# A change to a kernel

A Trainium2 kernel in raw Bass. Each change is traced through the code before it is run; then its result is given, and at the end why.

## The inputs

From the reference program:

~~~python
D_MODEL = 1024
BATCH = 1
SEQ = 512
DEPTH = 2
HEAD_DIM = 64
N_GROUP_HEADS = 4
GROUP_WIDTH = N_GROUP_HEADS * HEAD_DIM
MIX_WIDTH = 4 * GROUP_WIDTH
MLA_Q_RANK = 256
MLA_KV_RANK = 128
MLA_NOPE = 64
MLA_ROPE = 32
MLA_V = 64
SWA_KV_HEADS = 2
SWA_WINDOW = 128
IDX_HEADS = 8
IDX_DIM = 32
DSA_TOPK = 256
FOX_HEADS = 4
D_FF = 4 * D_MODEL
ROPE_THETA = 10000.0
Q_BLOCK = 128
EPS = 1e-6
IN_SPLITS = (
    MLA_Q_RANK, MLA_KV_RANK, MLA_ROPE,
    GROUP_WIDTH, SWA_KV_HEADS * HEAD_DIM, SWA_KV_HEADS * HEAD_DIM,
    GROUP_WIDTH, GROUP_WIDTH, GROUP_WIDTH, IDX_HEADS * IDX_DIM, IDX_DIM, IDX_HEADS,
    GROUP_WIDTH, GROUP_WIDTH, GROUP_WIDTH, FOX_HEADS,
)
IN_WIDTH = sum(IN_SPLITS)
DEPTH_2 = 1
HEADS_PER_GROUP = 8
ATTN_GROUPS = ((128, 1), (512, 4), (2048, 16))
N_GROUPS = len(ATTN_GROUPS)
N_ATTN_HEADS = N_GROUPS * HEADS_PER_GROUP
ATTN_WIDTH = HEADS_PER_GROUP * HEAD_DIM
QKV_WIDTH = N_GROUPS * 3 * ATTN_WIDTH
BLOCK = 128
POOL_WINDOWS = (2, 4, 8, 16)
def setup_inputs(seed=0):
    out = dict(first_inputs(seed))
    for name, value in second_inputs(seed + 1).items():
        if name != "x":
            out[name + "_2"] = value
    return out
def setup_inputs(seed=0):
    import zlib
    import numpy as np
    out = dict(_drawn_inputs(seed))
    spreads = {}
    factors = {'mla_q_norm': 8.0,
     'mla_kv_norm': 6.039,
     'swa_sinks': 8.0,
     'fox_b_f': 2.867,
     'norm_g_2': 3.683,
     'b_ada_2': 8.0,
     'pool_scale_2': 3.308}
    for name, (base, spread) in spreads.items():
        noise = np.random.default_rng([zlib.crc32(name.encode()), seed]).standard_normal(out[name].shape)
        drawn = base * np.exp(spread * noise) if base else spread * noise
        out[name] = __import__('jax').numpy.asarray(drawn.astype(out[name].dtype))
    for name, factor in factors.items():
        out[name] = (out[name] * factor).astype(out[name].dtype)
    return out
~~~

## The kernel

This version passes the check below. Parts that the changes do not touch are left out, as marked.

~~~python
from contextlib import ExitStack
import itertools
import math
import numpy as np
import concourse.bass as bass
from concourse import mybir
F32 = mybir.dt.float32
F32R = mybir.dt.float32r
BF16 = mybir.dt.bfloat16
ALU = mybir.AluOpType
ACT = mybir.ActivationFunctionType
AX = mybir.AxisListType
P = 128
D_MODEL = 1024
SEQ = 512
DEPTH = 2
TT = SEQ // P
# ... lines 18 to 39 left out
HALF_K = KT // 2
RAW_SLOTS = 4
SPLIT_SLOTS = 2
JOB_IDX, JOB_A, JOB_B, JOB_C, JOB_D, JOB_V = range(6)
# ... lines 44 to 46 left out
FFN_JOB = OUT_JOB + 2
FFN_GROUPS = 4
UP_JOBS = 2
# ... lines 50 to 53 left out
NP = len(PRODUCTS)
P_A11, P_A12, P_S2, P_S1, P_S3, P_S4, P_A22 = range(NP)
# ... lines 56 to 60 left out
def ffn_pieces():
    order = [("U", 0, n) for n in range(4)]
    for g in range(FFN_GROUPS):
        more = g + 1 < FFN_GROUPS
# ... lines 65 to 105 left out
QK_NO, PT_NO, TAKER = number_turns()
# ... lines 107 to 130 left out
    at = {}
# ... lines 132 to 166 left out
    half = dim // 2
# ... lines 168 to 174 left out
    before = np.where(j > i, 0.0, NEG)
# ... lines 176 to 263 left out
        at = dict(zip(ROLES, (MORE_RAW, s[0], s[1], s[2], s[3])))
# ... lines 265 to 267 left out
        at = roles[-1]
# ... lines 269 to 289 left out
    counts, at = [0] * (RAW_SLOTS + 1), {}
    def add(key, slot, parts=1):
        counts[slot] += 16 * parts
        at[key] = counts[slot]
# ... lines 294 to 318 left out
        self.nc, self.at = nc, at
    def place(self, name, shape, dt=F32):
# ... lines 321 to 324 left out
        self.at = -(-self.at // LINE) * LINE
def build(nc, A, out):
    ctx = ExitStack()
    with ctx:
# ... lines 329 to 357 left out
        X = base.place("X", [P, TT, D_MODEL])
# ... lines 359 to 446 left out
        xn2 = room.place("xn2", [P, TT, D_MODEL])
# ... lines 448 to 461 left out
        def again(at, name, dt=F32, shape=(P, 4, SEQ)):
# ... lines 463 to 478 left out
        var2, root2, rstd2, newton2 = (room.place(n, [P, 2, TT]) for n in ("var2", "root2", "rstd2", "newton2"))
# ... lines 480 to 484 left out
        S = ctx.enter_context(nc.psum_tensor("S", [P, 4, 512], F32))
# ... lines 486 to 526 left out
        mod_filled, mod_taken, scaled_ready = sem("mod_filled"), sem("mod_taken"), sem("scaled_ready")
        half_squared, xn2_ready = sem("half_squared"), sem("xn2_ready")
# ... lines 529 to 541 left out
        def blocks_upto(a, l, g):
            return (l * FFN_GROUPS + g) * (1 if a in WHOLE else 2)
# ... lines 544 to 546 left out
        def wait_source(eng, l, piece, hh):
# ... lines 548 to 550 left out
            elif PRODUCTS[n][1][0] == "T":
                eng.wait_ge(sum_made[PRODUCTS[n][1]], 2 * (l * FFN_GROUPS + g) + hh + 1)
# ... lines 553 to 563 left out
        def wait_taken(eng, l, g, p, r=1):
            eng.wait_ge(sum_taken, 2 * product_no(l, g, p) + r + 1)
        def wait_raw_free(sp, l, slot_c):
            g = FFN_GROUPS - 1
            if slot_c == 1:
                wait_product_split(sp, l, g, P_S2)
                sp.wait_ge(sum_made["T1"], 2 * (l * FFN_GROUPS + g) + 2)
                sp.wait_ge(sum_made["T4"], 2 * (l * FFN_GROUPS + g) + 2)
            else:
                wait_product_split(sp, l, g, (P_S1, None, P_S3, P_A22)[slot_c])
# ... lines 574 to 601 left out
        def second_loads(sp):
            for job in range(OUT2 + 2):
                for half in range(2):
                    c = 2 * job + half
                    if c < RAW_SLOTS:
                        wait_raw_free(sp, DEPTH - 1, c)
                    else:
                        sp.wait_ge(low_ready, PIECE0 + c + 1)
# ... lines 610 to 616 stand in the diff
                    sp.dma_start(bias_near[:], skewed(0, B2_H, 0, 2 * P)).then_inc(bias_loaded, 16)
                    sp.wait_ge(mod_filled, 2)
                    sp.dma_start(pool_w, A["pool_w_2"][0].rearrange("g c e -> c g e")).then_inc(pool_w_loaded, 16)
                    sp.wait_ge(x_scaled, 1)
# ... lines 621 to 627 left out
            for t in range(TT):
                for half, ready in enumerate((left_ready, out_ready)):
                    at = slice(512 * half, 512 * half + 512)
                    sp.wait_ge(ready, t + 1)
                    sp.dma_start(out[0, P * t:P * t + P, at], X[:, t, at]).then_inc(out_saved, 16)
# ... lines 633 to 646 left out
            return v.rearrange("p (n w) -> p n w", w=P if g else 2 * P)
        SCALED_ORDER = [(0, 1), (1, 1), (2, 0), (3, 0), (0, 0), (1, 0), (2, 1), (3, 1)]
        def second_squares(act, first, end):
            for no, (t, half) in enumerate(SCALED_ORDER):
# ... lines 651 to 659 stand in the diff
                                   accum_out=halves[:, half, n, t:t + 1]).then_inc(half_squared, 1)
        def second_scalar(act, last_piece):
            def ahead(job, half):
                c = 2 * (job + 1) + half
                s = raw_slot(DEPTH, c)
                if job + 1 < OUT2 + 1:
                    act.wait_ge(raw_loaded[s], LOADED[DEPTH, c])
# ... lines 667 to 672 left out
                else:
                    act.wait_ge(half_used, DEPTH * LAYER_JOBS + job + 1 - (2 if job >= OUT2 else 0))
                act.activation(w_hi[:, c % SPLIT_SLOTS], raw[:, s], ACT.Copy).then_inc(high_ready, 1)
            second_squares(act, 6, 8)
            act.wait_ge(var_ready, DEPTH + 1)
# ... lines 678 to 687 left out
            def exponentials2(g, i):
# ... lines 689 to 691 left out
                for e in range(2):
                    part = own(g, by_tile(g, prob2[:, it % 2, e, :]), blocks)
                    for n in range(tiles):
                        h = 2 * (tile0 + n) + e
                        ins = act.activation(part[:, n, :], part[:, n, :], ACT.Exp,
# ... lines 697 to 705 left out
            def merge_exponentials(no):
                act.wait_ge(combine_max, no)
                act.activation(part_a[:], part_a[:], ACT.Exp)
                act.activation(part_b[:], part_b[:], ACT.Exp).then_inc(combine_exp, 1)
            def side2():
                for g in B2_GROUPS:
                    for before, now in host_order(g):
                        if before is not None:
                            take_odd(g, before)
                        if now is not None:
                            exponentials2(g, now)
                        yield
                        if before is not None:
# ... lines 719 to 759 left out
            def left_half(t):
                act.wait_ge(tail_rooted, t + 1)
                act.activation(X[:, t, 0:512], left_rows[:, t, :], ACT.Copy, scale=rstd[:, t:t + 1]).then_inc(left_ready, 1)
            for j in range(2):
                at = slice(512 * j, 512 * j + 512)
                for t in range(TT):
                    act.wait_ge(x_added, TT * j + t + 1)
                    act.activation(xn2[:, t, at], X[:, t, at], ACT.Square, scale=D_MODEL ** -0.5,
                                   accum_out=halves[:, j, 0, t:t + 1]).then_inc(half_squared, 1)
                    if j:
                        if t:
                            left_half(t - 1)
                        act.wait_ge(var_ready, DEPTH + 1 + t + 1)
                        act.activation(std[:, t:t + 1], var[:, t:t + 1], ACT.Sqrt).then_inc(std_ready, 1)
            left_half(TT - 1)
        def second_vector(dve, step, root, normal_rows):
# ... lines 776 to 779 left out
            def scaled_row(t):
                dve.wait_ge(std_ready, DEPTH + 1 + t + 1)
# ... lines 782 to 787 left out
                dve.scalar_tensor_tensor(X[:, t, 512:D_MODEL], X[:, t, 512:D_MODEL], r, gain_row[:, 512:D_MODEL],
                                         ALU.mult, ALU.mult).then_inc(out_ready, 1)
            def gate_weights():
                for half in range(2):
                    c = 2 * (OUT2 + 1) + half
                    s = raw_slot(DEPTH, c)
                    dve.wait_ge(raw_loaded[s], LOADED[DEPTH, c])
# ... lines 795 to 797 left out
            total = newton2[:]
            step.done(dve.tensor_tensor(total, halves[:, 0], halves[:, 1], ALU.add))
            dve.tensor_scalar(var2[:, 1, :], total[:, 1, :], 1.0 / D_MODEL, EPS, ALU.mult, ALU.add)
            step.done(dve.tensor_scalar(var2[:, 0, :], total[:, 0, :], 1.0 / D_MODEL, None, ALU.mult))
            step.done(dve.scalar_tensor_tensor(var2[:, 0, :], var2[:, 1, :], EPS, var2[:, 0, :], ALU.mult, ALU.add))
# ... lines 803 to 810 stand in the diff
                        at = slice(512 * n, 512 * n + 512)
                        ins = dve.tensor_tensor(gate_row[:, at], G[:, 2 + n, :], gate_row[:, at], ALU.add)
                    ins.then_inc(mod_taken, 1)
                if t == 0:
                    dve.wait_ge(mod_filled, 1)
                    step.done(dve.tensor_tensor(mod[:], G[:, 1, 0:2 * KT], mod_b[:], ALU.add))
# ... lines 817 to 822 stand in the diff
                                  ALU.subtract).then_inc(tr_drained, 1)
            def row_maxima(g, i):
                it = item_base(g) + i
                _, m, tile0, tiles, blocks = ITEMS2[g][i]
# ... lines 827 to 836 left out
                for e in range(2):
                    heads = slice(2 * tile0 + e, 2 * (tile0 + tiles) + e - 1, 2)
                    ins = dve.tensor_reduce(head_max[:, g, m, heads], own(g, by_tile(g, prob2[:, it % 2, e, :]), blocks),
                                            AX.X, ALU.max)
# ... lines 841 to 850 left out
            def take_output(g, i):
# ... lines 852 to 855 left out
                rows = sum_b if g == 2 else sum_a
                dve.tensor_copy(rows[:, m, 2 * HD * tile0:2 * HD * tile0 + n], S[:, 2 * (it % 2), 0:n]).then_inc(o_drained, 1)
# ... lines 858 to 860 left out
            def combine(no, m_a, d_a, m_b, d_b, last):
# ... lines 862 to 864 left out
                dve.wait_ge(combine_exp, no)
# ... lines 866 to 875 left out
                for rows, part in ((sum_a, part_a), (sum_b, part_b)):
                    for t in range(TT):
                        ins = dve.tensor_tensor(heads_of(rows[:, t, ov]), heads_of(rows[:, t, ov]),
                                                part[:, t, :].unsqueeze(2).broadcast_to([P, B2_H, HD]), ALU.mult)
# ... lines 880 to 883 left out
            for t in range(TT):
                ins = dve.scalar_tensor_tensor(X[:, t, :], X[:, t, :], rstd2[:, 1, t:t + 1], gain_row[:], ALU.mult, ALU.mult)
            ins.then_inc(x_scaled, 1)
            dve.wait_ge(bias_loaded, 3 * 16)
            for gn, g in enumerate(B2_GROUPS):
                for before, now in host_order(g):
                    if before is not None:
                        take_even(g, before)
                    if now is not None:
                        row_maxima(g, now)
                    if before is not None:
# ... lines 895 to 917 left out
            for g, w in enumerate(POOL_WINDOWS):
# ... lines 919 to 957 left out
            for j in range(2):
                at = slice(512 * j, 512 * j + 512)
                for t in range(TT):
                    dve.wait_ge(bank_filled, unit2(OUT2 + j) + t + 1)
                    if not j:
# ... lines 963 to 965 left out
                        dve.tensor_tensor(X[:, t, at], X[:, t, at], tmp, ALU.add).then_inc(x_added, 1)
                        dve.wait_ge(x_added, t + 1)
                        dve.tensor_tensor(left_rows[:, t, :], X[:, t, at], gain_row[:, at], ALU.mult)
                        continue
                    dve.tensor_tensor(X[:, t, at], X[:, t, at], G[:, t, :], ALU.add).then_inc(x_added, 1)
# ... lines 971 to 978 left out
        def second_tensor(pe, three, product, in_rows, in_columns, turn):
# ... lines 980 to 993 left out
            for t in range(TT):
                pe.wait_ge(xn2_ready, t + 1)
                for k in range(HALF_K):
                    ins = pe.transpose(S[:, k, P * t:P * t + P], xn2[:, t, P * k:P * k + P], ident)
                    if t == TT - 1:
                        ins.then_inc(tr_filled, 1)
            pe.wait_ge(mod_taken, 1)
            def column_ready(k):
                pe.wait_ge(tr_drained, TR2_NORM + k + 1 + PAIR_CREDIT)
# ... lines 1003 to 1008 stand in the diff
                _, m, tile0, tiles, blocks = ITEMS2[g][i]
                if it >= 2:
                    pe.wait_ge(o_drained, OV0 + it - 1 + PAIR_CREDIT)
                q = slice(P * m, P * m + P)
# ... lines 1013 to 1020 left out
            def give_probs(g, i):
# ... lines 1022 to 1024 left out
                for e, filled in enumerate((even2_filled, odd2_filled)):
# ... lines 1026 to 1046 left out
            def side2():
                for gn, g in enumerate(B2_GROUPS):
                    all_drained(QKV + 3 * gn + 3)
                    for before, now in host_order(g):
                        if before is not None:
                            give_probs(g, before)
                        if now is not None:
                            give_scores(g, now)
                        yield
                        if before is not None:
# ... lines 1057 to 1064 left out
            for gn, g in enumerate(B2_GROUPS):
                for s in range(3):
                    job = QKV + 3 * gn + s
                    rows = every_fourth(h_hi, h_lo) if g else in_rows(h_hi, h_lo)
                    product(unit2(job), piece2(job), rows if s == 2 else in_columns(h_hi, h_lo),
# ... lines 1070 to 1094 left out
            for e in range(2):
                for half, (hi, lo) in enumerate(((at_hi, at_lo), (pt_hi, pt_lo))):
# ... lines 1097 to 1141 left out
        def _(sp):
            def cols(w, l, half, c0, c1, k0=0):
                rows = slice((k0 + half * HALF_K) * P, (k0 + (half + 1) * HALF_K) * P)
                return w[bass.ds(l, 1), rows, c0:c1].rearrange("l (k p) n -> p (l k) n", p=P)
# ... lines 1146 to 1149 left out
            for l in range(DEPTH):
                number = l * LAYER_PIECES
                for c in range(FIRST_GROUP_PIECE):
# ... lines 1153 to 1167 left out
                    if c == 0 and l == 0:
                        for t in range(TT):
                            sp.dma_start(X[:, t, :], A["x"][0, P * t:P * t + P, :]).then_inc(x_loaded[t], 16)
# ... lines 1171 to 1211 left out
                def load_down(g, role):
                    rows = D_MODEL * g + 512 * (role in ("B21", "B22"))
                    n0 = 512 * (role in ("B11", "B21"))
                    slot = role_slot(l, g, role)
                    sp.dma_start(raw_at(slot), A["w_down"][l, rows:rows + 512, n0:n0 + 512].rearrange("(k p) n -> p k n", p=P)
                                 ).then_inc(raw_loaded[slot], 16)
                def load_modulation(count):
                    if l < DEPTH - 1:
# ... lines 1220 to 1240 left out
                for g in range(1, FFN_GROUPS):
                    sums = 2 * (l * FFN_GROUPS + g)
# ... lines 1243 to 1245 left out
                    wait_product_split(sp, l, g - 1, P_S3)
# ... lines 1247 to 1250 left out
                    wait_product_split(sp, l, g - 1, P_S4)
# ... lines 1252 to 1259 left out
                    wait_product_split(sp, l, g - 1, P_A22)
# ... lines 1261 to 1265 left out
                if l == DEPTH - 1:
# ... lines 1267 to 1270 left out
        def _(pool):
            pool.sem_inc(low_ready, RAW_SLOTS)
            def split_low(l, number, c, n=512):
                pool.wait_ge(high_ready, number + 1)
                for k in range(0, HALF_K, 2):
                    part = slice(k, k + 2)
                    ins = pool.tensor_tensor(w_lo[:, c % SPLIT_SLOTS, part, 0:n], raw[:, raw_slot(l, c), part, 0:n],
                                             w_hi[:, c % SPLIT_SLOTS, part, 0:n].bitcast(F32), ALU.subtract)
# ... lines 1279 to 1285 left out
            def scale_probs(i, done):
                pool.wait_ge(inv_ready, done + (NB + i + 1))
                part = prob[:, i % 2, :, 0:P * len(key_tiles(i))]
                inverse = inv_sum[:, i % 4, :].unsqueeze(2).broadcast_to([P, 2, part.shape[2]])
                pool.tensor_tensor(part, part, inverse, ALU.mult).then_inc(prob_scaled, 1)
            for l in range(DEPTH):
# ... lines 1292 to 1300 left out
                def up_low(g, n):
                    f = FFN_AT["U", g, n]
                    for hh in range(2):
                        part = slice(2 * hh, 2 * hh + 2)
                        pool.wait_ge(ffn_high, l * LAYER_HALVES + 2 * f + hh + 1)
                        pool.tensor_tensor(w_lo[:, f % SPLIT_SLOTS, part], raw_at(up_slot(l, g, n))[:, part],
                                           w_hi[:, f % SPLIT_SLOTS, part].bitcast(F32), ALU.subtract).then_inc(ups_low, 1)
                def weights_sum(g, name, minuend, place, t2_half):
                    for hh in range(2):
                        part = slice(2 * hh, 2 * hh + 2)
                        pool.wait_ge(sum_made["T2"], t2_half + hh + 1)
                        pool.tensor_tensor(raw_at(place)[:, part], raw_at(minuend)[:, part],
                                           raw_at(role_slot(l, g, "T2"))[:, part], ALU.subtract).then_inc(sum_made[name], 1)
                for g in range(FFN_GROUPS):
                    t2_half = 2 * (l * FFN_GROUPS + g)
# ... lines 1316 to 1320 left out
                        weights_sum(g, "T1", role_slot(l, g, "B22"), role_slot(l, g, "B11"), t2_half)
                    if g + 1 < FFN_GROUPS:
                        up_low(g + 1, 0)
                    if g + 1 < FFN_GROUPS:
                        wait_product_split(pool, l, g, P_S1)
# ... lines 1326 to 1331 stand in the diff
        @block.scalar
        def _(act):
            def split_high(l, c, jobs_before, n=512):
                s = raw_slot(l, c)
                act.wait_ge(raw_loaded[s], LOADED[l, c])
                if l and c < 2:
                    wait_summed(act, l - 1, FFN_GROUPS - 1, (P_S4, P_A22)[c])
# ... lines 1339 to 1343 left out
            def square_sum(t, first=0, end=D_MODEL, to=sumsq):
                return act.activation(junk[:, t, first:end], X[:, t, first:end], ACT.Square, accum_out=to[:, t:t + 1])
# ... lines 1346 to 1348 left out
            def high_T(gain, tr, first=0, end=KT):
                for k in range(first, end):
                    act.wait_ge(tr_filled, tr + (k + 1))
                    scale = 1.0 if gain is None else gain[:, k:k + 1]
# ... lines 1353 to 1361 left out
            for l in range(DEPTH):
# ... lines 1363 to 1365 left out
                def ahead(job, half):
                    if job == OUT_JOB + 1:
                        weight_high(half)
                        return
                    split_high(l, 2 * (job + 1) + half, jobs + (job + 1), A_W if job == JOB_IDX else 512)
                def weight_half(f, hh):
                    part = slice(2 * hh, 2 * hh + 2)
# ... lines 1373 to 1388 left out
                    act.activation(w_hi[:, f % SPLIT_SLOTS, part], piece_source(l, FFN_ORDER[f])[:, part], ACT.Copy
                                   ).then_inc(ffn_high, 1)
                def weight_high(f):
                    for hh in range(2):
                        weight_half(f, hh)
                def rows_out(job, t, parts):
# ... lines 1395 to 1397 left out
                    if job == JOB_A:
                        for n, (at, width) in enumerate(((0, 256), (256, 128))):
# ... lines 1400 to 1406 left out
                def rows_parts(job, t):
# ... lines 1408 to 1410 left out
                    rows = {JOB_IDX: rows_idx, JOB_B: rows_b, JOB_A: rows_a, JOB_V: rows_v, JOB_C: rows_c}[job]
                    return [(rows[:, t, :], G[:, t, 0:PROJ_N[job]])]
# ... lines 1413 to 1502 left out
                else:
                    high_T(gain1, tr + TR_NORM1, 0, HALF_K)
                    last_piece()
                    wait_taken(act, l - 1, FFN_GROUPS - 1, P_A22)
# ... lines 1507 to 1525 left out
                def take_qk(p, units_now):
                    for n in units_now:
                        m, (what, _, at), no = head_width(p), qk_places(p)[n], QK_NO[p, n]
                        if TAKER[no]:
                            act.wait_ge(turn_filled, turns + (no + 1))
                            act.activation(qkT[0:m, p % 2, at, :], G[0:m, turn_bank(no), :], ACT.Copy,
# ... lines 1532 to 1545 left out
                def part_high(part):
# ... lines 1547 to 1549 left out
                    ins = act.activation(w_hi[:, c % SPLIT_SLOTS, part], raw[:, raw_slot(l, c), part], ACT.Copy)
                    if part.stop == HALF_K:
# ... lines 1552 to 1589 left out
                def up_tile(g, j, t):
                    no = TT * (FFN_JOB + UP_JOBS * g + j) + t + 1
                    act.wait_ge(bank_filled, unit + no)
                    tile = hidden[:, 2 * j:2 * j + 2, t, :]
                    act.activation(tile, G[:, t, :].rearrange("p (h n) -> p h n", h=2), ACT.Relu).then_inc(bank_drained, 1)
                    act.wait_ge(bank_drained, unit + no + UNITS_CREDIT)
                    act.activation(tile, tile, ACT.Square).then_inc(squared, 1)
                def block_high(g, a, hh=None):
                    part = slice(0, HALF_K) if hh is None else slice(2 * hh, 2 * hh + 2)
                    if a[0] == "S":
                        act.wait_ge(sum_made[a], blocks_upto(a, l, g) + (hh or 0) + 1)
                    else:
                        tiles = TT * (2 * (l * FFN_GROUPS + g) + (a != "A11"))
                        act.wait_ge(squared, tiles + (HALF_K if hh is None else 2 * hh + 2))
                    if a == "S4":
                        wait_summed(act, l, g, P_A11)
                    if a == "A11" and g:
                        wait_summed(act, l, g - 1, P_S4)
                    act.activation(high_of[a][:, part], sum_of[a][:, part], ACT.Copy).then_inc(act_high[a], 1)
                def products_high(g):
                    at = lambda p: FFN_AT["P", g, p]
                    more, last = g + 1 < FFN_GROUPS, l == DEPTH - 1
                    up_tile(g, 1, 3)
                    weight_half(at(P_A12), 0)
                    block_high(g, "A12", 1)
                    block_high(g, "S2", 1)
                    weight_half(at(P_A12), 1)
                    weight_high(at(P_S2))
                    block_high(g, "S1")
                    weight_high(at(P_S1))
                    block_high(g, "A22")
                    weight_half(at(P_S3), 0)
                    block_high(g, "S4")
                    weight_half(at(P_S3), 1)
                    if more:
                        up = lambda n: FFN_AT["U", g + 1, n]
                        weight_high(up(0))
                        weight_high(at(P_S4))
                        weight_high(up(1))
                        weight_high(at(P_A22))
                        for t in range(3):
                            up_tile(g + 1, 0, t)
                        weight_high(up(2))
                        up_tile(g + 1, 0, 3)
                        first_blocks_high(g + 1)
                        weight_high(up(3))
                        second_blocks_high(g + 1)
                        return
                    if last:
                        second_squares(act, 0, 2)
                    weight_high(at(P_S4))
                    weight_high(at(P_A22))
                    if last:
                        second_squares(act, 2, 4)
                    else:
                        wait_taken(act, l, g, P_S3)
                        for t in (2, 3):
# ... lines 1647 to 1655 stand in the diff
                            left_square(t)
                def left_square(t):
                    act.activation(junk_left[:, t, :], X[:, t, 0:512], ACT.Square, accum_out=sumsq_left[:, t:t + 1])
                def first_blocks_high(g):
# ... lines 1660 to 1662 left out
                def second_blocks_high(g):
                    weight_high(FFN_AT["P", g, P_A11])
# ... lines 1665 to 1669 left out
                weight_high(FFN_AT["U", 0, 2])
                for t in range(TT):
                    up_tile(0, 0, t)
                weight_high(FFN_AT["U", 0, 3])
                first_blocks_high(0)
                second_blocks_high(0)
                for g in range(FFN_GROUPS):
                    products_high(g)
                def last_piece(l=l):
                    split_high(l + 1, 1, 0, 512 if l == DEPTH - 1 else IDX_W)
            second_scalar(act, last_piece)
        @block.vector
        def _(dve):
# ... lines 1683 to 1702 left out
            def normal_rows(norm_no, root_no, rows):
                inverse_norms(norm_no, root_no)
                for t in range(TT):
                    ins = dve.tensor_scalar(rows[:, t, :], X[:, t, :], rstd[:, t:t + 1], None, ALU.mult)
                return ins
            def low_T(gain, hi_no, first=0, end=KT):
                for k in range(first, end):
                    dve.wait_ge(hi_ready, hi_no + (k + 1))
                    scale = 1.0 if gain is None else gain[:, k:k + 1]
                    dve.scalar_tensor_tensor(h_lo[:, k, :], S[:, k % 4, :], scale, h_hi[:, k, :].bitcast(F32),
                                             ALU.mult, ALU.subtract).then_inc(tr_drained, 1)
            def rotate(rows, table, heads, half, first=0, end=TT):
                shape = [P, end - first, heads, half]
                x1, x2 = rows[:, first:end, :, 0:half], rows[:, first:end, :, half:2 * half]
# ... lines 1717 to 1727 left out
            for l in range(DEPTH):
# ... lines 1729 to 1754 left out
                def top_rounds(count=None):
                    if count is None:
# ... lines 1757 to 1813 left out
                def window_maxima(n):
# ... lines 1815 to 1817 left out
                    step.done(dve.tensor_reduce(neg_max[:, half, :], S[:, 2 * half:2 * half + 2, 0:width], AX.X, ALU.max,
# ... lines 1819 to 1878 left out
                for n in range(IDX_PRODUCTS):
# ... lines 1880 to 1883 left out
                    part = S[:, n % 4, 0:P * (qt + 1)]
                    if h == 0:
                        dve.tensor_scalar(acc, part, w, None, ALU.mult).then_inc(idx_drained, 1)
                    else:
                        dve.wait_ge(idx_drained, l * IDX_PRODUCTS + (n + IDX_CREDIT))
                        dve.scalar_tensor_tensor(acc, part, w, acc, ALU.mult, ALU.add).then_inc(idx_drained, 1)
# ... lines 1890 to 1910 left out
                def take_qk(p, units_now):
                    for n in units_now:
                        m, (what, _, at), no = head_width(p), qk_places(p)[n], QK_NO[p, n]
                        if not TAKER[no]:
                            dve.wait_ge(turn_filled, turns + (no + 1))
                            dve.tensor_scalar(qkT[0:m, p % 2, at, :], G[0:m, turn_bank(no), :], score_scale(p) if what == "q" else 1.0,
                                              None, ALU.mult).then_inc(even_drained, 1)
                def row_maxima(i):
                    width, half = P * len(key_tiles(i)), i % 2
                    dve.wait_ge(score_filled, score0 + (i + 1))
                    dve.tensor_reduce(neg_max[:, half, :], S[:, 2 * half:2 * half + 2, 0:width], AX.X, ALU.max,
# ... lines 1922 to 1963 left out
                def add_to_x(first_unit, col, scale=None, tiles=range(TT)):
                    for t in tiles:
                        dve.wait_ge(bank_filled, first_unit + (t + 1))
                        dst = X[:, t, 512 * col:512 * col + 512]
                        factor = 1.0 if scale is None else scale[:, t:t + 1]
# ... lines 1969 to 1976 left out
                last = l == DEPTH - 1
# ... lines 1978 to 1986 left out
                def squares_ready(g, j, hh):
                    dve.wait_ge(squared, TT * (2 * (l * FFN_GROUPS + g) + j) + 2 * hh + 2)
                def wait_made(name, g, hh):
                    dve.wait_ge(sum_made[name], blocks_upto(name, l, g) + hh + 1)
                def block_sum(g, name, first, second, op, hh):
                    part = slice(0, HALF_K) if hh is None else slice(2 * hh, 2 * hh + 2)
                    return dve.tensor_tensor(sum_of[name][:, part], sum_of[first][:, part], sum_of[second][:, part], op)
# ... lines 1994 to 2003 left out
                def sum_s4(g):
# ... lines 2005 to 2007 left out
                    dve.wait_ge(sum_made["S4"], l * FFN_GROUPS + g + 1)
                def block_low(g, a, hh=None):
                    part = slice(0, HALF_K) if hh is None else slice(2 * hh, 2 * hh + 2)
                    dve.wait_ge(act_high[a], blocks_upto(a, l, g) + (hh or 0) + 1)
                    dve.tensor_tensor(low_of[a][:, part], sum_of[a][:, part], high_of[a][:, part].bitcast(F32), ALU.subtract
                                      ).then_inc(act_low[a], 1)
                def weight_low(g, p, hh):
                    f = FFN_AT["P", g, p]
                    part = slice(2 * hh, 2 * hh + 2)
                    dve.wait_ge(ffn_high, l * LAYER_HALVES + 2 * f + hh + 1)
                    dve.tensor_tensor(w_lo[:, f % SPLIT_SLOTS, part], raw_at(product_slot(l, g, p))[:, part],
                                      w_hi[:, f % SPLIT_SLOTS, part].bitcast(F32), ALU.subtract).then_inc(downs_low, 1)
                def sum_t3(g):
# ... lines 2021 to 2023 left out
                    for hh in range(2):
                        part = slice(2 * hh, 2 * hh + 2)
                        dve.tensor_tensor(to[:, part], other[:, part], to[:, part], ALU.subtract).then_inc(sum_made["T3"], 1)
                def sum_t2(g):
# ... lines 2028 to 2030 left out
                    for hh in range(2):
                        part = slice(2 * hh, 2 * hh + 2)
                        dve.wait_ge(sum_made["T3"], 2 * (l * FFN_GROUPS + g) + hh + 1)
                        dve.tensor_tensor(to[:, part], a[:, part], b[:, part], ALU.add).then_inc(sum_made["T2"], 1)
                def take_sum(g, p, r):
                    tokens, half, before = GOES_TO[p]
                    wait_summed(dve, l, g, p, r)
                    if before is not None:
                        wait_taken(dve, l, g, before, r)
# ... lines 2040 to 2053 stand in the diff
                def sum_of_weights(g, name, role, minuend):
                    for hh in range(2):
                        part = slice(2 * hh, 2 * hh + 2)
                        dve.wait_ge(sum_made["T2"], 2 * (l * FFN_GROUPS + g) + hh + 1)
                        dve.tensor_tensor(raw_at(role_slot(l, g, role))[:, part], raw_at(role_slot(l, g, minuend))[:, part],
                                          raw_at(role_slot(l, g, "T2"))[:, part], ALU.subtract).then_inc(sum_made[name], 1)
# ... lines 2060 to 2062 left out
                def sum_t4(g):
                    wait_product_split(dve, l, g, P_A12)
                    sum_of_weights(g, "T4", "B21", "B21")
                def before_products(g):
                    weight_low(g, P_A11, 0)
                    weight_low(g, P_A11, 1)
                    sums_s1_s2(g, 0)
                    block_low(g, "A12", 0)
                def group(g):
                    more = g + 1 < FFN_GROUPS
                    sums_s1_s2(g, 1)
                    weight_low(g, P_A12, 0)
                    block_low(g, "A12", 1)
                    weight_low(g, P_A12, 1)
# ... lines 2077 to 2079 left out
                    weight_low(g, P_S2, 0)
                    take_sum(g, P_A11, 0)
                    weight_low(g, P_S2, 1)
                    take_sum(g, P_A11, 1)
                    block_low(g, "S1")
                    weight_low(g, P_S1, 0)
                    take_sum(g, P_A12, 0)
                    weight_low(g, P_S1, 1)
                    take_sum(g, P_A12, 1)
                    take_sum(g, P_S2, 0)
                    take_sum(g, P_S2, 1)
                    weight_low(g, P_S3, 0)
# ... lines 2092 to 2105 stand in the diff
                    if more:
                        add_modulation(2)
# ... lines 2108 to 2116 stand in the diff
                        sum_t3(g + 1)
# ... lines 2118 to 2126 stand in the diff
                        before_products(g + 1)
                def first_blocks_low(g):
                    for a in ("A11", "S3"):
                        for hh in range(2):
# ... lines 2131 to 2144 left out
                for g in range(FFN_GROUPS):
# ... lines 2146 to 2149 left out
        def _(pe):
            def three(dst, a_hi, a_lo, b_hi, b_lo, first, last, more=False):
                pe.matmul(dst, a_hi, b_hi, start=first, stop=False, skip_group_check=more)
                pe.matmul(dst, a_hi, b_lo, start=False, stop=False, skip_group_check=more)
                return pe.matmul(dst, a_lo, b_hi, start=False, stop=last, skip_group_check=more)
            def product(unit, number, operands, n=512, inputs_ready=None, between=None, hosted=None, tile_ready=None):
                for half in range(2):
# ... lines 2157 to 2161 left out
                    for pos, (t, kk) in enumerate(order):
# ... lines 2163 to 2191 left out
            def x_columns(k, t):
                return X[:, t, P * k:P * k + P]
# ... lines 2194 to 2212 left out
            for l in range(DEPTH):
# ... lines 2214 to 2299 left out
                def give_more(n):
                    kind = SIDE[n][0]
                    if kind == "P":
                        pe.wait_ge(score_drained, l * LAYER_SC + (SCORE[n] + 1 + PAIR_CREDIT))
                        for e, filled in enumerate((side_even, side_odd)):
# ... lines 2305 to 2309 left out
                    rows, at = (rows_a, 2 * P) if kind == "L" else (rows_b, P)
                    turn_columns(bank(n, 0), lambda t: rows[:, t, at:at + P]).then_inc(side_even, 1)
# ... lines 2312 to 2325 left out
                def window_output(n):
# ... lines 2327 to 2329 left out
                    for e in range(2):
                        for b, kb in enumerate(tiles):
# ... lines 2332 to 2335 left out
                if l == 0:
                    pe.wait_ge(tr_drained, tr + TR_NORM1 + PAIR_CREDIT)
                    for t in range(TT):
                        pe.wait_ge(x_loaded[t], 16)
                        for k in range(HALF_K):
                            ins = pe.transpose(S[:, k, P * t:P * t + P], X[:, t, P * k:P * k + P], ident)
# ... lines 2342 to 2344 left out
                else:
                    for k in range(HALF_K):
                        wait_taken(pe, l - 1, FFN_GROUPS - 1, P_S4 if k < 2 else P_A22, 1 if k < 2 else k - 2)
                        turn_rows(tr + TR_NORM1, x_columns, k, k + 1)
                product(unit + TT * JOB_IDX, number + 2 * JOB_IDX, in_rows(h_hi, h_lo, IDX_W), IDX_W,
                        tile_ready=lambda k: pe.wait_ge(tr_drained, tr + (TR_NORM1 + k + 1 + PAIR_CREDIT)),
                        hosted=half_turned(tr + TR_NORM1, lambda: wait_taken(pe, l - 1, FFN_GROUPS - 1, P_A22) if l else None))
# ... lines 2352 to 2363 left out
                def unit_taken(no):
                    who = TAKER[no]
                    pe.wait_ge(odd_drained if who else even_drained,
                               l * taken_by(who, LAYER_TURNS) + taken_by(who, no) + PAIR_CREDIT)
                def units_taken(no):
                    pe.wait_ge(even_drained, l * taken_by(0, LAYER_TURNS) + taken_by(0, no) + PAIR_CREDIT)
                    pe.wait_ge(odd_drained, l * taken_by(1, LAYER_TURNS) + taken_by(1, no) + PAIR_CREDIT)
                def give_qk(p, units_now):
                    for n in units_now:
                        (what, e, _), no = qk_places(p)[n], QK_NO[p, n]
                        if no >= 4:
                            unit_taken(bank_before(no))
                        elif no:
                            pe.wait_ge(bank_drained, unit + (TT * (PROJ_JOBS - 1) + no + 1 + UNITS_CREDIT))
                        for t in range(TT):
                            src = head_rows(p, what, e, t)
                            ins = pe.transpose(G[0:src.shape[1], turn_bank(no), P * t:P * t + P], src, ident)
# ... lines 2381 to 2403 left out
                def give_probs(i):
                    pe.wait_ge(prob_scaled, item0 + (i + 1))
                    for e in range(2):
                        no = PT_NO[i, e]
# ... lines 2408 to 2523 left out
~~~

## The check

Each version is built for the chip and then run in the instruction-level simulator with its race detector on. The run must end, and the outputs must be finite and agree with the reference within bounds. A version can fail by a data race, a semaphore race, a deadlock, NaN or inf, wrong values, a read of memory that it has not written, or a refusal by the build. The simulator fills memory that was never written with NaN and refuses most reads of bytes that still belong to an earlier tile.

## Change 1, to the kernel above

~~~diff
--- before.py
+++ after.py
@@ -610,7 +610,7 @@
                     s = raw_slot(DEPTH, c)
                     sp.dma_start(raw[:, s], weights2(job, half)).then_inc(raw_loaded[s], 16)
                 if job == QKV + 1:
-                    sp.wait_ge(xn2_ready, TT)
+                    sp.wait_ge(xn2_ready, 2 * TT)
                     sp.wait_ge(skew_saved, 16)
                     for g in (1, 2):
                         sp.dma_start(bias_far[:, g - 1], skewed(g * B2_H, B2_H, P, P)).then_inc(bias_loaded, 16)
@@ -651,9 +651,11 @@
                 if not first <= no < end:
                     continue
                 at = slice(512 * half, 512 * half + 512)
-                act.wait_ge(scaled_ready, no + 1)
-                for n, rows in enumerate((xn2, X)):
-                    k = 2 * no + n
+                wait_taken(act, DEPTH - 1, FFN_GROUPS - 1, (P_A12, P_S3, P_S4, P_A22)[no // 2], no % 2)
+                for place, (n, rows) in enumerate(((1, X), (0, xn2))):
+                    k = 2 * no + place
+                    if rows is xn2:
+                        act.wait_ge(scaled_ready, no + 1)
                     if k >= 2:
                         act.wait_ge(half_squared, k - 1)
                     act.activation(relu[:, n, :], rows[:, t, at], ACT.Square,
@@ -803,8 +805,11 @@
             dve.engine_nop().then_inc(var_ready, 1)
             dve.wait_ge(std_ready, DEPTH + 1)
             root(var2[:], root2[:], rstd2[:], newton2[:])
+            def normal_half(t, half):
+                part = xn2[:, t, 512 * half:512 * half + 512]
+                dve.tensor_scalar(part, part, rstd2[:, 0, t:t + 1], None, ALU.mult).then_inc(xn2_ready, 1)
             for t in range(TT):
-                dve.tensor_scalar(xn2[:, t, :], xn2[:, t, :], rstd2[:, 0, t:t + 1], None, ALU.mult).then_inc(xn2_ready, 1)
+                normal_half(t, 0)
                 if t == TT - 1:
                     dve.wait_ge(mod_filled, 2)
                     for n in range(2):
@@ -817,6 +822,9 @@
                     dve.scalar_tensor_tensor(mod[:, KT:2 * KT], mod[:, KT:2 * KT], 1.0, norm_col[:], ALU.add,
                                              ALU.mult).then_inc(mod_ready, 1)
             for k in range(KT):
+                if k == 2:
+                    for t in range(TT):
+                        normal_half(t, 1)
                 dve.wait_ge(full_ready, k + 1)
                 step.done(dve.tensor_copy(h_hi[:, k, :], h_full[:, k % 2, :]))
                 dve.tensor_tensor(h_lo[:, k, :], h_full[:, k % 2, :], h_hi[:, k, :].bitcast(F32),
@@ -1003,6 +1011,8 @@
             def second_half_turned(pos):
                 if pos < TT * HALF_K and pos % TT == TT - 1:
                     k = HALF_K + pos // TT
+                    if k == HALF_K:
+                        pe.wait_ge(xn2_ready, 2 * TT)
                     turn(S[:, k % 4, :], lambda t: xn2[:, t, P * k:P * k + P])
             def give_scores(g, i):
                 it = item_base(g) + i
@@ -1326,6 +1336,7 @@
                         weights_sum(g, "T4", role_slot(l, g, "B21"), role_slot(l, g, "B21"), t2_half)
                         for n in range(1, 4):
                             up_low(g + 1, n)
+            pool.wait_ge(scaled_ready, 2 * TT)
             with pool.Fori(0, (TOTAL_PIECES - PIECE0) // RAW_SLOTS) as i:
                 for c in range(RAW_SLOTS):
                     split_low(DEPTH, i * RAW_SLOTS + (PIECE0 + c), c)
@@ -1647,9 +1658,9 @@
                             left_square(t)
                     split_high(l + 1, 0, 0, 512 if last else IDX_W)
                     if last:
+                        second_squares(act, 4, 6)
                         act.activation(std[:], inv_square[:], ACT.Sqrt).then_inc(tables_warm, 1)
                         act.wait_ge(tables_warm, 2)
-                        second_squares(act, 4, 6)
                     else:
                         wait_taken(act, l, g, P_S4)
                         for t in (0, 1):
@@ -2040,14 +2051,14 @@
                     t, at = 2 * tokens + r, slice(512 * half, 512 * half + 512)
                     dve.scalar_tensor_tensor(X[:, t, at], S[:, 2 * LONG_BANK[p] + r, :], inv_square[:, t:t + 1], X[:, t, at],
                                              ALU.mult, ALU.add).then_inc(sum_taken, 1)
-                def scale_rows(g, p):
+                def scale_rows(g, p, rows=range(2)):
                     if not last or g < FFN_GROUPS - 1:
                         return
                     tokens, half, _ = GOES_TO[p]
                     if p == P_A12:
                         dve.wait_ge(b2_loaded, 6 * 16)
                     at = slice(512 * half, 512 * half + 512)
-                    for r in range(2):
+                    for r in rows:
                         wait_taken(dve, l, g, p, r)
                         t = 2 * tokens + r
                         dve.tensor_tensor(xn2[:, t, at], X[:, t, at], gain_row[:, at], ALU.mult).then_inc(scaled_ready, 1)
@@ -2092,14 +2103,18 @@
                     weight_low(g, P_S3, 1)
                     if not more:
                         sum_t4(g)
-                        scale_rows(g, P_A12)
                     block_low(g, "S4")
+                    if not more:
+                        weight_low(g, P_S4, 0)
                     block_low(g, "A22")
                     if more:
                         add_modulation(1)
+                    else:
+                        scale_rows(g, P_A12)
                     take_sum(g, P_S1, 0)
                     take_sum(g, P_S1, 1)
-                    weight_low(g, P_S4, 0)
+                    if more:
+                        weight_low(g, P_S4, 0)
                     take_sum(g, P_S3, 0)
                     take_sum(g, P_S3, 1)
                     weight_low(g, P_S4, 1)
@@ -2108,9 +2123,9 @@
                     weight_low(g, P_A22, 0)
                     weight_low(g, P_A22, 1)
                     scale_rows(g, P_S3)
-                    take_sum(g, P_S4, 0)
-                    take_sum(g, P_S4, 1)
-                    scale_rows(g, P_S4)
+                    for r in range(2):
+                        take_sum(g, P_S4, r)
+                        scale_rows(g, P_S4, (r,))
                     if more:
                         add_modulation(1)
                         sum_s3(g + 1, 0)
@@ -2118,9 +2133,9 @@
                         sum_s3(g + 1, 1)
                         add_modulation(1)
                         first_blocks_low(g + 1)
-                    take_sum(g, P_A22, 0)
-                    take_sum(g, P_A22, 1)
-                    scale_rows(g, P_A22)
+                    for r in range(2):
+                        take_sum(g, P_A22, r)
+                        scale_rows(g, P_A22, (r,))
                     if more:
                         sum_t2(g + 1)
                         add_modulation(1)
~~~

### Trace

1. Hunks in order.
- a. `second_loads`: SP waits for `xn2_ready` 8 in place of 4 before the bias loads.
- b. `second_squares`: adds `wait_taken` on `sum_taken`, squares X first and `xn2` second, and moves the `scaled_ready` wait to just before the `xn2` square. Touches `relu[:, n]`, `halves`, `half_squared`.
- c. `normal_half`: DVE scales `xn2` in halves of 512 columns; left halves go first, one `xn2_ready` each.
- d. The right halves are scaled at `k == 2` of the `h_hi`/`h_lo` loop.
- e. PE waits for `xn2_ready` 8 at `k == HALF_K`.
- f. Pool waits for `scaled_ready` 8 before its `Fori` of `split_low`.
- g. ScalarE issues `second_squares(act, 4, 6)` before the warming `Sqrt`.
- h. `scale_rows` gains a `rows` argument.
- i. Last group: `weight_low(g, P_S4, 0)` goes earlier and `scale_rows(g, P_A12)` later.
- j, k. `take_sum` and `scale_rows` alternate per `r` for `P_S4` and `P_A22`.

2. `xn2_ready` counts (a, c, d, e). TT = 4 and HALF_K = 4. DVE makes increments 1 to 4 for left halves t = 0..3 and 5 to 8 for right halves. PE's `pe.wait_ge(xn2_ready, t + 1)` guards transposes with k < 4, columns 0..511 of tile t, which is what increment t+1 covers. `second_half_turned` has k = 4 at pos 3 and reads columns 512..639 of all tiles behind the wait for 8; k = 5..7 follow on the PE queue. The total is 8, which SP's wait meets exactly.

3. Can hunk d close a cycle? The right halves come after DVE's `full_ready` waits for 1 and 2. Those depend on `tr_filled` for k = 0, 1, given during the first-half transposes, which need `xn2_ready` 4 only. `mod_taken` is also incremented before the k loop. PE reaches pos 3 after `column_ready(0)`, needing `tr_drained` for k = 0, which DVE gives before k = 2. DVE therefore reaches `k == 2` with PE not yet past its wait for 8. SP's delayed loads come after job `QKV + 1`; DVE's `mod_filled` waits precede the k loop and cannot depend on a load that already stood behind `xn2_ready` 4, since `mod_filled` 2 is awaited in the same trip t = 3. `normal_half(t, 1)` reads `rstd2`, written earlier by `root`, which ends each instruction with `step.done`, and `xn2` right halves whose ScalarE squares precede `var_ready`.

4. X reads in hunk b. `SCALED_ORDER` pairs with products: no 0,1 → `P_A12` r 0,1 (tiles (0,1), (1,1)); no 2,3 → `P_S3` ((2,0), (3,0)); no 4,5 → `P_S4` ((0,0), (1,0)); no 6,7 → `P_A22` ((2,1), (3,1)). This is the order in which DVE calls `scale_rows`, before and after the change, so `scaled_ready` no+1 still names the same tile. `scale_rows` itself waits `wait_taken(dve, l, g, p, r)` for the same p and r, so the new ScalarE wait names the `take_sum` that finishes that X half. `product_no` follows the order A11, A12, S2, S1, S3, S4, A22, which is DVE's `take_sum` order, so `sum_taken` values are monotone and single-sourced.

5. The `relu` scratch in hunk b. The write goes to `relu[:, n, :]`. Sequence: k=0 X→n=1, k=1 xn2→n=0, k=2 X→n=1, k=3 n=0. For k=2 the wait is `half_squared >= 1`, the completion of k=0, the previous writer of slot 1. For k=15 it is 14, completion of k=13, slot 0. Alternation is kept, and the total of 16 increments is unchanged. `halves[:, half, n, t]` is indexed by n, so `xn2` sums stay in index 0 and X sums in index 1.

6. Does the first write to `relu` now come too early? Before, k=0 stood behind `scaled_ready` 1; now behind `sum_taken` for `P_A12` r 0 and its place on the ScalarE queue, after `weight_half(at(P_S3), 1)`. The old `scale_rows(g, P_A12)` stood after `take_sum(g, P_S2, 1)`, `weight_low(g, P_S3, 1)`, `sum_t4(g)` and `dve.wait_ge(b2_loaded, 6 * 16)`. The wait `act.wait_ge(sum_made[a], ...)` in `block_high(g, "S4")` still precedes the square. The placement of `relu` is left out, so which earlier bytes it shares cannot be stated; the printed lines show no other access to it in this window.

7. Cycle between ScalarE and DVE in the last group (i)? ScalarE order: `block_high` A22, `weight_half(P_S3, 0)`, `block_high` S4, `weight_half(P_S3, 1)`, `second_squares(act, 0, 2)`, then `weight_high(at(P_S4))`. `second_squares(act, 0, 2)` holds, at no = 0 and `rows is xn2`, `act.wait_ge(scaled_ready, 1)`.

8. DVE order for l = 1, g = 3, where `more` is false: `sum_t4(g)`, `block_low(g, "S4")`, `weight_low(g, P_S4, 0)`, `block_low(g, "A22")`, `scale_rows(g, P_A12)`. `scaled_ready` is incremented only in `scale_rows`, which returns early unless `last` and g = 3. Its first increment is in `scale_rows(g, P_A12)`, so it is 0 until DVE gets there.

9. What does `weight_low(g, P_S4, 0)` wait for? `dve.wait_ge(ffn_high, l * LAYER_HALVES + 2 * f + hh + 1)` with `f = FFN_AT["P", g, P_S4]`, hh = 0. `ffn_high` is incremented in `weight_half`, once per half piece, in piece order. Before `second_squares(act, 0, 2)` ScalarE has issued halves up to `weight_half(at(P_S3), 1)`; in the last group no up pieces lie between `P_S3` and `P_S4`, so the count stands at `l * LAYER_HALVES + 2 * f`, one short. The missing increment is `weight_half(f, 0)` inside `weight_high(at(P_S4))`, issued after `second_squares(act, 0, 2)`.

10. The cycle. DVE stops at the `ffn_high` wait, ahead of `scale_rows(g, P_A12)`. ScalarE runs the X square of no = 0, whose `wait_taken` is met since `take_sum(g, P_A12, 0)` is earlier on DVE, then stops at `scaled_ready >= 1`, ahead of `weight_high(at(P_S4))`. The Trainium skill, "PSUM — Partial Sum Buffer", states that the ScalarE and VectorE queues are strict FIFO, so neither instruction behind a blocked wait can pass it. The lines `if last: second_squares(act, 0, 2)` and `weight_high(at(P_S4))` are outside the diff and keep their order. In the old code `scale_rows(g, P_A12)` came before `weight_low(g, P_S4, 0)`, which is what let ScalarE proceed. Each engine now waits for the other on every schedule.

11. Remaining places. For `more` groups the DVE order is as before, apart from `scale_rows` calls that return at once. Hunk f waits for 8, the total of four products × 2 rows, which the cycle never lets arrive. Hunk g: no 4,5 need `scaled_ready` 5, 6, given after `take_sum(g, P_S4, r)`, needing only pieces already issued. Hunks j and k keep the increment order. No new operand type or allocation appears.

12. Weighing. The cycle of steps 7 to 10 is certain and is met in the last FFN group of layer 1, before any of hunks a, c, d, e run. An earlier candidate is the advanced `relu` write of step 6, which no printed line shows to conflict. The forecast is a deadlock between `dve.wait_ge(ffn_high, ...)` and `act.wait_ge(scaled_ready, no + 1)`.

Verdict before the run: it deadlocks (chance of passing: 3 in 100).

### Result

The version deadlocked.

~~~text
DeadlockException: Deadlock detected!
simulate(): machine quiescent with 9 timeline(s) still parked — deadlock:
  Core 0: DVE waits for ACT, ACT waits for DVE.
  The program has branches, so an instruction said to be still to come may never run.
  Core 0: DVE is stuck at I-6223 (TensorTensor, kernel.py:2029): ffn_high (Sem159) is 172 and must be >= 173. ACT I-3122 (Activation, kernel.py:1400) would add 1, but comes 6 instructions after I-3113, where ACT is stuck; 3 more instructions would add to it.
  Core 0: ACT is stuck at I-3113 (Activation, kernel.py:661): scaled_ready (Sem204) is 0 and must be >= 1. DVE I-6228 (TensorTensor, kernel.py:2064) would add 1, but comes 3 instructions after I-6223, where DVE is stuck; 7 more instructions would add to it.
  Core 0: PL is stuck at I-1032 (RegisterMove, just before kernel.py:1287): scaled_ready (Sem204) is 0 and must be >= 8. DVE I-6228 (TensorTensor, kernel.py:2064) would add 1, but comes 3 instructions after I-6223, where DVE is stuck; 7 more instructions would add to it.
  Core 0: SP is stuck at I-534 (DMACopy, kernel.py:611): downs_low (Sem161) is 108 and must be >= 112. DVE I-6223 (TensorTensor, kernel.py:2029) would add 1, but DVE is stuck at it; 3 more instructions would add to it.
  Core 0: PE is stuck at I-13808 (EventSemaphore, just before kernel.py:2167): downs_lo
~~~

## Trying a fix

Step 10's cycle: DVE needs `ffn_high` 173 and has 172, ACT needs `scaled_ready` 1 and has 0. PL, waiting for 8, and SP, for `downs_low` 112, are behind DVE; PE's entry is cut. Calling `scale_rows(g, P_A12)` before the hoisted `weight_low` feeds ACT first.

~~~diff
--- before.py
+++ after.py
@@ -2105,6 +2105,4 @@
                         sum_t4(g)
                     block_low(g, "S4")
-                    if not more:
-                        weight_low(g, P_S4, 0)
                     block_low(g, "A22")
                     if more:
@@ -2112,4 +2110,5 @@
                     else:
                         scale_rows(g, P_A12)
+                        weight_low(g, P_S4, 0)
                     take_sum(g, P_S1, 0)
                     take_sum(g, P_S1, 1)
~~~

`scaled_ready` 1 and 2 now precede DVE's wait for `ffn_high` 173, so ACT can finish `second_squares(act, 0, 2)` and reach `weight_high(at(P_S4))`. The `weight_low` call still precedes `take_sum(g, P_S1, 0)`; a left-out slot wait there is likely met by PE alone. No count changes. The remaining risk is a fault in the later `xn2` or Pool hunks that the deadlock hid; a pass is likely. Chance of passing: 82 in 100.

The patched version passed the check.

The run confirms that the cycle is gone and that no fault hid behind it in the simulator; the patched version was not run on a chip. The patch cures the fault: `scaled_ready` 1 and 2 are given ahead of the `ffn_high` wait. It gives up part of the hoist, since `weight_low(g, P_S4, 0)` now follows `scale_rows(g, P_A12)`. The forecast's slot wait was a guess at left-out lines. No hunk was tested alone.

## Why change 1 failed

The deciding rule is queue order: the Trainium skill, "PSUM — Partial Sum Buffer", states that the ScalarE and VectorE queues are strict FIFO, so an increment behind a blocked wait cannot be given. Before the change `scale_rows(g, P_A12)` came before `weight_low(g, P_S4, 0)`, so ScalarE was released first. A chip would hang too (not run), since the waits cannot be met in any schedule.

The trace in hindsight. Steps 7 to 10 decided it, and they hold. One reason in step 3 does not hold: in trip t = 3 the fourth `xn2_ready` increment comes before `dve.wait_ge(mod_filled, 2)`, so that order does not show `mod_filled` to be independent of the delayed loads; the patched version, which keeps SP's wait for 8 and ran to the end, shows that no cycle arises there. Step 3 rested on left-out lines for the source of `full_ready` and `mod_filled`; step 4 inferred `product_no` and `GOES_TO` without their text; step 9 took the piece order from `ffn_pieces`, mostly left out, and the message bears out its count. Step 6's doubt over the earlier `relu` write is settled for the simulator only: the patched version leaves ScalarE's order as the change made it, that write included, and the check found no race.

To carry over. When a wait is moved earlier on one engine's queue, find the instruction that gives the awaited count on the other engine and list the waits ahead of it there; if one needs an increment that now sits behind the moved wait, the two queues deadlock.
